# A change to a kernel

A Trainium2 kernel in raw Bass. Each change is traced through the code before it is run; then its result is given, and at the end why.

## The inputs

From the reference program:

~~~python
D_MODEL = 1024
BATCH = 1
SEQ = 512
DEPTH = 1
EPS = 1e-6
N_SUB = 3
D_FF = 2816
CHUNK = 64
HG_HEADS = 4
HG_DK = 128
HG_DV = 128
HG_QK = HG_HEADS * HG_DK
HG_WIDTH = HG_HEADS * HG_DV
GLA_HEADS = 4
GLA_DK = 64
GLA_DV = 128
GLA_K = GLA_HEADS * GLA_DK
GLA_V = GLA_HEADS * GLA_DV
GLA_RANK = 16
GLA_NORMALIZER = 16.0
IN_SPLITS = (HG_QK, HG_QK, HG_WIDTH, HG_WIDTH,
             GLA_K, GLA_K, GLA_V, GLA_V, GLA_RANK,
             D_MODEL, D_MODEL)
IN_WIDTH = sum(IN_SPLITS)
IN_OFFSETS = tuple(int(o) for o in np.cumsum(IN_SPLITS)[:-1])
kernel_name = 'hybrid_hgrn2_gla_macaron_adaln'
_drawn_inputs = setup_inputs
def setup_inputs(seed: int = 0) -> dict:
    key = jax.random.key(seed)
    ks = jax.random.split(key, 20)
    D = D_MODEL
    def w(k, shape, fan_in, s=1.0):
        return jax.random.normal(k, shape, jnp.float32) * (s * fan_in ** -0.5)
    return {
        'x': jax.random.normal(ks[0], (BATCH, SEQ, D), jnp.float32),
        'c': jax.random.normal(ks[1], (BATCH, D), jnp.float32),
        'w_ada': w(ks[2], (DEPTH, D, N_SUB * 3 * D), D, 0.5),
        'b_ada': 0.02 * jax.random.normal(ks[3], (DEPTH, N_SUB * 3 * D), jnp.float32),
        'norm_gains': 1.0 + 0.02 * jax.random.normal(ks[4], (DEPTH, N_SUB, D), jnp.float32),
        'ffn1_w_in': w(ks[5], (DEPTH, D, 2 * D_FF), D),
        'ffn1_w_down': w(ks[6], (DEPTH, D_FF, D), D_FF),
        'w_in_mix': w(ks[7], (DEPTH, D, IN_WIDTH), D),
        'w_gk_up': w(ks[8], (DEPTH, GLA_RANK, GLA_K), GLA_RANK),
        'b_gk_up': 0.1 * jax.random.normal(ks[9], (DEPTH, GLA_K), jnp.float32),
        'lb_logits': 0.5 * jax.random.normal(ks[10], (DEPTH + 1, HG_QK), jnp.float32),
        'hg_norm': 1.0 + 0.02 * jax.random.normal(ks[11], (DEPTH, HG_DV), jnp.float32),
        'gla_norm': 1.0 + 0.02 * jax.random.normal(ks[12], (DEPTH, GLA_DV), jnp.float32),
        'w_up_hg': w(ks[13], (DEPTH, HG_WIDTH, D), HG_WIDTH),
        'w_up_gla': w(ks[14], (DEPTH, GLA_V, D), GLA_V),
        'w_out': w(ks[15], (DEPTH, D, D), D),
        'ffn2_w_in': w(ks[16], (DEPTH, D, 2 * D_FF), D),
        'ffn2_w_down': w(ks[17], (DEPTH, D_FF, D), D_FF),
        'final_norm': 1.0 + 0.02 * jax.random.normal(ks[18], (D,), jnp.float32),
    }
def setup_inputs(seed=0):
    import zlib
    import numpy as np
    out = dict(_drawn_inputs(seed))
    spreads = {}
    factors = {'b_ada': 3.137,
     'norm_gains': 8.0,
     'b_gk_up': 8.0,
     'lb_logits': 8.0,
     'hg_norm': 8.0,
     'gla_norm': 8.0,
     'final_norm': 2.906}
    for name, (base, spread) in spreads.items():
        noise = np.random.default_rng([zlib.crc32(name.encode()), seed]).standard_normal(out[name].shape)
        drawn = base * np.exp(spread * noise) if base else spread * noise
        out[name] = __import__('jax').numpy.asarray(drawn.astype(out[name].dtype))
    for name, factor in factors.items():
        out[name] = (out[name] * factor).astype(out[name].dtype)
    return out
~~~

## The kernel

This version passes the check below. Parts that the changes do not touch are left out, as marked.

~~~python
from contextlib import ExitStack
import concourse.bass as bass
from concourse import mybir
def trunk_program(nc, x, c, w_ada, b_ada, norm_gains, ffn1_w_in, ffn1_w_down, w_in_mix, w_gk_up, b_gk_up,
                  lb_logits, hg_norm, gla_norm, w_up_hg, w_up_gla, w_out, ffn2_w_in, ffn2_w_down,
                  final_norm, out):
    F32, F32R, BF16, I8 = mybir.dt.float32, mybir.dt.float32r, mybir.dt.bfloat16, mybir.dt.int8
    ACT, ALU = mybir.ActivationFunctionType, mybir.AluOpType
    ds = bass.ds
    P = 128
    T = x.shape[1]
    D = x.shape[2]
    DB = D // P
    TT = T // P
    FF = ffn1_w_down.shape[1]
    FB = FF // P
# ... lines 17 to 23 left out
    AW = 512
    LN_FLOOR = 2.0 ** -63
    xv = x[0]
    ada = w_ada[0]
    widths = (512, 512, 512, 512, 256, 256, 512, 512, 16, D, D)
    at = [sum(widths[:i]) for i in range(len(widths))]
# ... lines 30 to 41 left out
    for j, (kind, _, half) in enumerate(MIX):
# ... lines 43 to 45 left out
    with ctx:
        def sb(name, shape, dt=F32):
            return ctx.enter_context(nc.sbuf_tensor(name, shape, dt))
        def sem(name):
            return ctx.enter_context(nc.semaphore(name))
        X = sb("X", [P, DB, T])
        RAW = [sb(f"RAW{s}", [P, UNIT]) for s in range(2)]
        WH = [sb(f"WH{s}", [P, UNIT], F32R) for s in range(2)]
        WL = [sb(f"WL{s}", [P, UNIT], F32R) for s in range(2)]
        S = sb("S", [P, T])
        PT = sb("PT", [P, 124])
        PST = sb("PST", [124, P])
        MOD = sb("MOD", [P, 9 * DB])
        AV = sb("AV", [P, 4, DB])
        GATE = sb("GATE", [P, 3, DB])
        COND = sb("COND", [P, DB])
        IDENT = sb("IDENT", [P, P])
        ONES = sb("ONES", [P, P])
        MASKF = sb("MASKF", [P, 64])
        MASK = sb("MASK", [P, 6, 64], I8)
        MASKD = sb("MASKD", [P, P], I8)
        RST = sb("RST", [P, T], BF16)
        R4 = sb("R4", [P, TT])
        SS = sb("SS", [P, TT])
        SHD = sb("SHD", [P, DB // 2])
        EPST = sb("EPST", [P, 1])
        LB = sb("LB", [P, HEADS])
        OML = sb("OML", [P, HEADS])
        LBD = sb("LBD", [P, HEADS])
# ... lines 75 to 80 stand in the diff
        base = arena_offset(nc, arena)
        def place(name, shape, offset, dt=F32):
            return nc.alloc_sbuf_tensor_at(name, shape, dt, offset=base + offset)
        HO = ARENA
        HH = place("HH", [P, DB, T], HO, F32R)
        HL = place("HL", [P, DB, T], HO + H_BYTES, F32R)
        OUTT = place("OUTT", [P, TT, D], HO)
        UH = place("UH", [P, FB, T], 0, F32R)
        UL = place("UL", [P, FB, T], FB * T * 4, F32R)
        NT = 2 * FB * T * 4 - 8192
        SG = place("SG", [P, 2, T], 2 * FB * T * 4)
        RMS = place("RMS", [P, T], 104448)
        TNH = place("TNH", [P, 4, T // 2], 94208)
        UF = place("UF", [P, FB, T], FB * T * 4)
# ... lines 95 to 101 left out
        LAST_K = (FB - 16, DB)
        LRAW = [place("LRAW0", [P, LAST_K[0], CW], HO + 2 * 2048), place("LRAW1", [P, LAST_K[1], CW], HO)]
        LWH = [place("LWH0", [P, LAST_K[0], CW], HO + 5 * 2048, F32R), place("LWH1", [P, LAST_K[1], CW], HO + 4 * 2048, F32R)]
        LWL = [place("LWL0", [P, LAST_K[0], CW], HO + H_BYTES + 5 * 2048, F32R),
               place("LWL1", [P, LAST_K[1], CW], HO + H_BYTES + 4 * 2048, F32R)]
        ADAW = [[place(f"ADAW{u}{s}", [P, 2, AW], o) for s, o in enumerate(at_)] for u, at_ in enumerate(
# ... lines 108 to 117 stand in the diff
        QHG = place("QHG", [P, HEADS, T], 0)
        KHG = place("KHG", [P, HEADS, T], 8192)
        CHG = place("CHG", [P, HEADS, T], 16384)
# ... lines 121 to 138 left out
        PS = ctx.enter_context(nc.psum_tensor("PS", [P, 8, 512], F32))
# ... lines 140 to 150 left out
        consts = sem("consts")
# ... lines 152 to 158 left out
        av_half = sem("av_half")
        low_in = [sem("low_in0"), sem("low_in1")]
        low_hi, low_lo = sem("low_hi"), sem("low_lo")
# ... lines 162 to 167 stand in the diff
        ssq_done = sem("ssq_done")
        x_ln, x_rms = sem("x_ln"), sem("x_rms")
        av_ready, t_ready = sem("av_ready"), sem("t_ready")
# ... lines 171 to 215 left out
        def rows_of(a):
            return slice(0, P) if a < HEADS else slice(64 * (a % 2), 64 * (a % 2) + 64)
# ... lines 218 to 235 left out
        def half_t(th):
            return slice(th * HT, (th + 1) * HT)
        TAIL_BANK = ((4, 5), (0, 1))
        FIN_BANK = ((2, 3), (6, 7))
        ROW = slice(HT, T)
# ... lines 241 to 254 left out
        def ada_buffer(piece, j):
            return ADAW[1 if piece >= LATE_PIECE else 0][j]
# ... lines 257 to 267 left out
        def _(sp):
            def load(n, nslot, dst_cols, src, wait=None):
                if wait is not None:
# ... lines 271 to 280 left out
            def load_ada0(half):
                for k in range(DB):
                    sp.dma_start(ADA0[:, half, k, :, :], ada_parts[:, k, 0:2, AW * half:AW * (half + 1)])\
# ... lines 284 to 287 left out
            for n, col in ((0, 0), (1, FF)):
                sp.dma_start(raw(n)[:, 0:KH, :], cols(w1, col, 0, KH)).then_inc(low_in[n], 16)
            load_ada0(1)
            for n, col in ((0, 0), (1, FF)):
                sp.dma_start(raw(n)[:, KH:DB, :], cols(w1, col, KH, KH)).then_inc(raw_in[n], 16)
            def load_down(base_n, i, w):
                for q in range(2):
                    for piece, (kb0, nk) in enumerate(((0, 8), (8, 8), (16, FB - 16))):
# ... lines 296 to 303 left out
            for j in range(11):
                n = N_F1DOWN + j
                kb0, nk = ((0, 8), (8, 8), (16, FB - 16))[j % 3]
                load(n, slot(n), raw(n, nk), cols(ffn1_w_down[0], j // 3 * CW, kb0, nk), n - 1)
                if j == 6:
                    sp.wait_ge(unit_done, 2 * NP)
                    sp.dma_start(LRAW[0][:, :, :], cols(ffn1_w_down[0], 3 * CW, 16, FB - 16)).then_inc(last_in, 16)
            wm = w_in_mix[0]
            for j, (kind, col, half) in enumerate(MIX):
                n = N_MIX + j
                width = RANK if kind == "low" else CW
                load(n, slot(n), raw(n, DB, width), cols(wm, col + half * CW, width=width), n - 1)
# ... lines 316 to 335 left out
            def store(t, cs):
                sp.dma_start(out[0, t * P:(t + 1) * P, cs], OUTT[:, t, cs]).then_inc(out_dma, 16)
            sp.wait_ge(fin_a, 2)
            store(0, slice(0, D))
            sp.wait_ge(fin_v, 2)
            store(1, slice(0, D))
            sp.wait_ge(fin_a, 3)
            store(2, slice(0, HEAD))
            sp.wait_ge(fin_v, 3)
            store(3, slice(0, HEAD))
            sp.wait_ge(fin_a, 4)
            store(2, slice(HEAD, D))
            sp.wait_ge(fin_v, 4)
            store(3, slice(HEAD, D))
            sp.wait_ge(out_dma, 16 * 6)
        @block.gpsimd
        def _(pool):
# ... lines 353 to 360 left out
                ins.then_inc(consts, 1)
            done(nc.gpsimd.memset(ONES[:, :], 1.0))
            done(nc.gpsimd.memset(IDENT[:, :], 0.0))
# ... lines 364 to 370 stand in the diff
            done(nc.gpsimd.tensor_copy(MASKD[:, :], IDENT[:, :]))
            done(nc.gpsimd.memset(blocks(RST[:, :], CHUNK)[:, :, 0], 0.0))
            for l, B in enumerate(LEVELS):
# ... lines 374 to 385 left out
            ada_rows = ada.rearrange("(k p) n -> p k n", p=P)
            def load_ada(piece):
                for j in range(4):
                    if piece not in (4, LATE_PIECE):
                        pool.wait_ge(ada_acc, DB * (piece - 1) + 2 * j + 2)
                    pool.dma_start(ada_buffer(piece, j)[:, :, :], ada_rows[:, 2 * j:2 * j + 2, piece * AW:(piece + 1) * AW])\
# ... lines 392 to 399 stand in the diff
            pool.wait_ge(sc_clear, 2)
            for p in range(6):
                cc = PREPS[p]["c"]
# ... lines 403 to 418 left out
            for piece in range(LATE_PIECE, NP + 7):
                load_ada(piece)
        @block.tensor
        def _(pe):
            mm = nc.tensor.matmul
# ... lines 424 to 427 left out
            def three(ps, whi, wlo, ahi, alo, start, stop):
                mm(ps, whi, ahi, start=start, stop=False)
                mm(ps, whi, alo, start=False, stop=False)
                return mm(ps, wlo, ahi, start=False, stop=stop)
            def unit(n, value, banks, ahi, alo, kb0=0, nk=DB, first=True, last=True, wait_h=None,
# ... lines 433 to 435 left out
                for k in range(nk):
                    if before is not None:
                        before(k)
                    if wait_h is not None:
                        pe.wait_ge(h_lo, wait_h + k + 1)
                    for m in range(max(width // P, 1)):
                        w = slice(m * P, min((m + 1) * P, width))
# ... lines 443 to 446 left out
            def unit_x(n, value, banks, ahi, alo, kb0=0, nk=DB, first=True, before=None):
                pe.wait_ge(unit_lo, value)
                whi, wlo = weights(n)
                for m in range(2):
                    for k in range(nk):
                        if m == 1 and before is not None:
                            before(k + 3)
                        w = slice(m * P, (m + 1) * P)
# ... lines 455 to 457 left out
            def unit_v(n, banks, before):
                pe.wait_ge(unit_lo, n + 1)
                whi, wlo = weights(n)
                for t in range(TT):
                    ps = PS[:, banks[t // 2], (t % 2) * CW:(t % 2 + 1) * CW]
                    tok = slice(t * P, (t + 1) * P)
                    for k in range(DB):
                        if k % 4 == 0:
                            before(2 * t + k // 4)
                        mm(ps, HH[:, k, tok], whi[:, k, :], start=k == 0, stop=False)
                        mm(ps, HL[:, k, tok], whi[:, k, :], start=False, stop=False)
                        ins = mm(ps, HH[:, k, tok], wlo[:, k, :], start=False, stop=k == DB - 1)
                ins.then_inc(unit_done, 1)
            def last_unit(e, ahi, alo, kb0, first, sum_at):
                pe.wait_ge(last_lo, e + 1)
                nk = LAST_K[e]
                for th in range(2):
                    for m in range(2):
                        w = slice(m * P, (m + 1) * P)
# ... lines 477 to 485 left out
            def half_sum(g, th):
                ps = PS[:, 7 - th, half_t(th)]
                if th == 0:
                    pe.wait_ge(sacc, SACC_LAST[g] + 8)
                    mm(ps, ONES[:, :], S[:, half_t(th)], start=True, stop=False)
                    pe.wait_ge(sq_ready, 8 + 10 * (g - 1) + 8)
                    mm(ps, ONES[:, :], SG[:, 1, half_t(th)], start=False, stop=True).then_inc(ssq_done, 1)
                else:
                    pe.wait_ge(sacc, SACC_LAST[g] + 10)
                    pe.wait_ge(mod_ready, LATE_PIECE if g == 1 else NP + 7)
                    mm(ps, ONES[:, :], S[:, half_t(th)], start=True, stop=True).then_inc(ssq_done, 1)
            def first_units(n0, banks, g):
                for th in range(2):
                    for u in range(2):
# ... lines 500 to 502 left out
                        for k in range(DB):
# ... lines 504 to 506 left out
                            for m in range(2):
                                w = slice(m * P, (m + 1) * P)
# ... lines 509 to 512 left out
            def sum_squares(g):
                pe.wait_ge(sacc, 9 * g + 9)
                mm(PS[:, 7, :], ONES[:, :], S[:, :], start=True, stop=True).then_inc(ssq_done, 1)
# ... lines 516 to 524 left out
            def normalised(b):
                for t in range(TT):
                    ins = mm(PS[:, TN0_BANK[b], t * P:(t + 1) * P], XST[:, t, b * P:(b + 1) * P], DIAG[:, t, :],
                             start=True, stop=True)
                ins.then_inc(tn_done, 1)
            def ada0_columns(half):
                return [(s, m, DB * s + 4 * half + m) for s in range(2) for m in range(4)]
            def ada0_reduce(half):
# ... lines 533 to 539 stand in the diff
                transpose_x(b)
            pe.wait_ge(cond_ready, 1)
            for k in PE_TERMS[0]:
                pe.wait_ge(ada0_in[k], 16)
                for j, (s, m, col) in enumerate(ada0_columns(0)):
                    mm(PS[:, 6, col:col + 1], ADA0[:, 0, k, s, m * P:(m + 1) * P], COND[:, k:k + 1],
# ... lines 546 to 551 left out
            pe.wait_ge(xready, 3)
            for b in (2, 3):
                normalised(b)
            for t in range(TT):
# ... lines 556 to 565 stand in the diff
                    if k == at:
                        ada_reduce(piece)
                return go
            def first_pair():
                for n in range(2):
                    pe.wait_ge(low_lo, n + 1)
                    whi, wlo = weights(n)
                    for k in range(DB // 2):
# ... lines 574 to 586 left out
                        if n == 1 and k == 3:
                            pe.wait_ge(mod_ready, 2)
                            ada0_reduce(1)
                        pe.wait_ge(h_lo, k + 1)
                        for m in range(2):
                            w = slice(m * P, (m + 1) * P)
                            three(PS[:, 2 * n + m, :], whi[:, k, w], wlo[:, k, w], HH[:, k, :], HL[:, k, :], k == 0, False)
                for n in range(2):
                    pe.wait_ge(unit_lo, n + 1)
                    whi, wlo = weights(n)
                    for k in range(DB // 2, DB):
                        pe.wait_ge(h_lo, k + 1)
                        for m in range(2):
                            w = slice(m * P, (m + 1) * P)
# ... lines 601 to 603 left out
            def down_pair(n0, q, value0, x_value, which, after_first=None, piece0=None):
                banks = (2 * q, 2 * q + 1)
                pe.wait_ge(xready, x_value)
                for piece, (kb0, nk) in enumerate(((0, 8), (8, 8), (16, FB - 16))):
                    if piece == 1:
                        pe.wait_ge(u_lo, 1 + NP * which + 8)
                        pe.wait_ge(u_hi, NP * which + 8)
# ... lines 611 to 617 stand in the diff
                        unit(n0 + piece, value0 + piece, banks, UH, UL, kb0, nk, first=piece == 0, last=piece == 2,
                             before=reducing)
                    if piece == 0 and after_first is not None:
                        after_first()
            def second_pair(which):
                for half in range(2):
# ... lines 624 to 626 left out
                    for k in range(DB):
                        for m in range(2):
                            w = slice(m * P, (m + 1) * P)
# ... lines 630 to 632 left out
            def product(bank, op, bhi, blo, start, signal):
                tile, at_ = op
                for k in range(4):
                    w = slice(4 * P * at_ + P * k, 4 * P * at_ + P * (k + 1))
                    hi, lo = WH[tile][:, w], WL[tile][:, w]
                    for j, (wt, at_tokens) in enumerate(((hi, bhi), (hi, blo), (lo, bhi))):
                        ins = mm(PS[:, bank, ROW], wt, at_tokens[:, k, :], start=start and k == 0 and j == 0,
# ... lines 640 to 676 left out
            for pair in range(3):
                n = N_F1DOWN + 3 * pair
                i, q = divmod(pair, 2)
                down_pair(n, q, n + 1, 8 + 2 * pair - 2, 0, piece0=3 * pair + 2)
            pe.wait_ge(xready, 8 + 2 * 3 - 2)
            for piece in range(2):
                n = N_F1DOWN + 9 + piece
# ... lines 684 to 690 stand in the diff
                        for th in range(2):
                            ins = three(PS[:, 2 + 2 * th + m, half_t(th)], whi[:, k, w], wlo[:, k, w],
                                        UH[:, 8 * piece + k, half_t(th)], UL[:, 8 * piece + k, half_t(th)],
# ... lines 694 to 696 left out
            def score_levels(a, g):
# ... lines 698 to 706 left out
                for j in range(2):
                    l = 2 * g + j
                    for t in range(TT):
                        ins = mm(PS[:, bank, 256 * j + 64 * t:256 * j + 64 * t + 64],
                                 KP[r, l, t * P:(t + 1) * P], QP[r, l, 64 * t:64 * t + 64], start=True, stop=True)
                ins.then_inc(score_done, 1)
            def score_diagonal(a):
# ... lines 714 to 716 left out
                for t in range(TT):
                    tok = slice(t * P, (t + 1) * P)
                    ins = mm(PS[:, 5, tok], k[r, tok], q[r, tok], start=True, stop=True)
                ins.then_inc(score_done, 1)
            def score_far(a):
# ... lines 722 to 725 left out
                for t in range(TT):
                    mm(PS[0:64, 6, 64 * t:64 * t + 64], KL[r, t * P:t * P + 64], QU[r, t * P + 64:(t + 1) * P],
                       start=True, stop=True)
                for j in range(2):
                    ins = mm(PS[:, 6, 256 + P * j:256 + P * (j + 1)], W256[r, 2 * j * P:(2 * j + 1) * P],
# ... lines 731 to 733 left out
                for j in range(2):
                    ins = mm(PS[:, 4, 256 * j:256 * (j + 1)], W512[r, j * P:(j + 1) * P], W512[r, 256:512],
                             start=True, stop=True)
                ins.then_inc(score_done, 1)
            def head_out(a):
# ... lines 739 to 744 left out
                for s in range(TT):
                    ins = mm(PS[:, 7, s * P:T], vv[:, s, hv * P:(hv + 1) * P], SC[:, s * T + s * P:(s + 1) * T],
                             start=s == 0, stop=s == TT - 1)
                ins.then_inc(pv_done, 1)
            def head_norm(a):
                pe.wait_ge(sq_o, a + 1)
                pe.wait_ge(og_done, a + 1)
                mm(PS[:, 7, :], ONES[:, :], norm_in(a)[0], start=True, stop=True).then_inc(n_done, 1)
            def gk_up():
# ... lines 754 to 757 left out
                for g in range(2):
                    ins = mm(PS[:, 6 + g, :], GKW[:, g * P:(g + 1) * P], S[0:RANK, :], start=True, stop=True)
# ... lines 760 to 797 left out
            for pair in range(DB // 2):
# ... lines 799 to 811 left out
                if pair >= 2:
                    pe.wait_ge(mod_ready, LATE_PIECE + 2 * pair - 2)
# ... lines 814 to 897 left out
        def _(act):
            A = nc.scalar.activation
            chain = [0]
            def self_wait(ins):
                chain[0] += 1
                ins.then_inc(act_self, 1)
                act.wait_ge(act_self, chain[0])
# ... lines 905 to 982 left out
            A(COND[:, :], PT[:, PC_C:PC_C + DB], ACT.Silu).then_inc(cond_ready, 1)
# ... lines 984 to 1255 left out
            def decay_gla(g):
# ... lines 1257 to 1263 left out
                A(S[:, :], S[:, :], ACT.Ln, bias=ONES[:, 0:1]).then_inc(gk_ln, 1)
# ... lines 1265 to 1341 left out
        def _(dve):
            V = nc.vector
            chain = [0]
            def self_wait(ins):
                chain[0] += 1
                ins.then_inc(dve_self, 1)
                dve.wait_ge(dve_self, chain[0])
# ... lines 1349 to 1355 left out
            def add_square(b, sq_val, acc_val):
                dve.wait_ge(sq_ready, sq_val)
                dve.wait_ge(sacc, acc_val)
                V.tensor_tensor(S[:, :], S[:, :], SG[:, b % 2, :], ALU.add).then_inc(sacc, 1)
            def clear_s():
                V.memset(S[:, :], 0.0).then_inc(sacc, 1)
            def half_add(b, th, gate):
                V.scalar_tensor_tensor(X[:, b, half_t(th)], PS[:, b - 4 + 2 * th, half_t(th)], GATE[:, gate, b:b + 1],
                                       X[:, b, half_t(th)], ALU.mult, ALU.add).then_inc(xready, 1)
            def normed(g, th, b):
                return TNH[:, (DB * th + b) % 4, :] if g == 1 else TN3[:, b, half_t(th)]
            def half_norm(g, th, b):
# ... lines 1368 to 1370 left out
                V.scalar_tensor_tensor(normed(g, th, b), X[:, b, half_t(th)], AV[:, g, b:b + 1], RMS[:, half_t(th)],
                                       ALU.mult, ALU.mult).then_inc(t_ready, 1)
            def half_lo(g, th, b):
                j = DB * th + b
                dve.wait_ge(h_hi, DB + 2 * DB * (g - 1) + j + 1)
                V.scalar_tensor_tensor(HL[:, b, half_t(th)], normed(g, th, b), MOD[:, 3 * DB * g + b:3 * DB * g + b + 1],
                                       HH[:, b, half_t(th)].bitcast(F32), ALU.add, ALU.subtract).then_inc(h_lo, 1)
# ... lines 1378 to 1381 left out
            def next_lo(n, part):
                half = UNIT // 2
                cut = slice(part * half, (part + 1) * half)
# ... lines 1385 to 1392 left out
            def half_add_square(b, th, sq_val, acc_val):
                dve.wait_ge(sq_ready, sq_val)
                dve.wait_ge(sacc, acc_val)
                V.tensor_tensor(S[:, half_t(th)], S[:, half_t(th)], SG[:, b % 2, half_t(th)], ALU.add).then_inc(sacc, 1)
# ... lines 1397 to 1424 left out
            def scale_vector(g):
                V.scalar_tensor_tensor(AV[:, g, :], MOD[:, 3 * DB * g + DB:3 * DB * g + 2 * DB], 1.0,
                                       PT[:, PC_GAIN + DB * g:PC_GAIN + DB * (g + 1)], ALU.add, ALU.mult).then_inc(av_ready, 1)
# ... lines 1428 to 1433 left out
            def ada_term(k, acc_tile, w, acc_val):
                if k == 0:
                    V.tensor_scalar(acc_tile, w, COND[:, 0:1], None, ALU.mult).then_inc(ada_acc, 1)
                else:
                    dve.wait_ge(ada_acc, acc_val)
                    V.scalar_tensor_tensor(acc_tile, w, COND[:, k:k + 1], acc_tile, ALU.mult, ALU.add).then_inc(ada_acc, 1)
            def ada0_term(half, k):
                dve.wait_ge(ada0_in[DB * half + k], 16)
                w = ADA0[:, half, k, :, :].rearrange("p s c -> p (s c)")
# ... lines 1443 to 1452 stand in the diff
                    return ap.rearrange("p (s b) -> p s b", b=DB)[:, :, 4 * half:4 * half + 4]
                dve.wait_ge(ada_red, 2 * half + 2)
                V.tensor_tensor(part(MOD[:, 0:2 * DB]), part(PS[:, 6, 0:2 * DB]), part(PT[:, PC_BADA:PC_BADA + 2 * DB]),
                                ALU.add).then_inc(mod_ready, 2)
                dve.wait_ge(mod_ready, 2 * half + 2)
                V.scalar_tensor_tensor(AV[:, 0, 4 * half:4 * half + 4], MOD[:, DB + 4 * half:DB + 4 * half + 4], 1.0,
                                       PT[:, PC_GAIN + 4 * half:PC_GAIN + 4 * half + 4], ALU.add, ALU.mult)\
                    .then_inc(av_ready if half else av_half, 1)
            def first_lo(b):
                if b == 0:
                    dve.wait_ge(av_half, 1)
                    self_wait(V.tensor_scalar(TN3[:, 0, :], TN0[:, 0, :], AV[:, 0, 0:1], MOD[:, 0:1], ALU.mult, ALU.add))
# ... lines 1465 to 1467 left out
                else:
                    V.scalar_tensor_tensor(HL[:, b, :], TN3[:, b, :], MOD[:, b:b + 1], HH[:, b, :].bitcast(F32),
                                           ALU.add, ALU.subtract).then_inc(h_lo, 1)
            def first_norm(b):
                dve.wait_ge(xready, b + 1)
                V.scalar_tensor_tensor(TN3[:, b, :], X[:, b, :], AV[:, 0, b:b + 1], RMS0[:, :], ALU.mult, ALU.mult)\
# ... lines 1474 to 1508 left out
            first_lo(5)
            high_split(1)
            first_norm(7)
# ... lines 1512 to 1523 stand in the diff
                                ALU.add).then_inc(mod_ready, 1)
            def first_token_sums():
                sh1 = MOD[:, 0:DB]
# ... lines 1527 to 1529 left out
                for k in range(4):
                    V.scalar_tensor_tensor(TS[:, 1, k, :], n22[:, k, :], sh1[:, 4 + k:5 + k], n12[:, k, :], ALU.add, ALU.subtract)\
                        .then_inc(t_made, 1)
                dve.wait_ge(t_made, 5)
                V.tensor_tensor(TS[:, 2, :, :], n11, TS[:, 1, :, :], ALU.add).then_inc(t_made, 1)
                dve.wait_ge(t_made, 6)
                for k in range(4):
                    V.scalar_tensor_tensor(TS[:, 3, k, :], n21[:, k, :], sh1[:, 4 + k:5 + k], TS[:, 2, k, :], ALU.add,
                                           ALU.subtract).then_inc(t_made, 1)
            def token_sums():
                sh3 = MOD[:, 6 * DB:7 * DB]
# ... lines 1541 to 1544 left out
                for k in range(4):
                    V.scalar_tensor_tensor(TS[:, 1, k, :], n22[:, k, :], SHD[:, k:k + 1], n12[:, k, :], ALU.add, ALU.subtract)\
                        .then_inc(t_made, 1)
                for k in range(4):
                    dve.wait_ge(t_made, 12 + k)
                    V.scalar_tensor_tensor(TS[:, 2, k, :], n11[:, k, :], sh3[:, k:k + 1], TS[:, 1, k, :], ALU.add, ALU.add)\
                        .then_inc(t_made, 1)
                for k in range(4):
                    dve.wait_ge(t_made, 16 + k)
                    V.scalar_tensor_tensor(TS[:, 3, k, :], n21[:, k, :], sh3[:, 4 + k:5 + k], TS[:, 2, k, :], ALU.add,
# ... lines 1555 to 1560 left out
            def up_times_gate(which, i, ps, to):
# ... lines 1562 to 1564 left out
                V.tensor_tensor(to, gate, ps, ALU.mult).then_inc(umul_done, 1)
# ... lines 1566 to 1573 left out
            def weight_sums(n, u, raw_val, after=True):
# ... lines 1575 to 1580 left out
                V.tensor_tensor(s1, a21, a22, ALU.add).then_inc(s_made, 1)
# ... lines 1582 to 1588 left out
            def sums_lo(which, u, j):
                dve.wait_ge(op_hi, 3 * u + 1 + 2 * j)
                tile = first_at(which) if j == 0 else 1 - first_at(which)
                w = slice(8 * P * (1 - j), 8 * P * (2 - j))
# ... lines 1593 to 1598 left out
            def last_quarter_lo(which, n, half, value):
                dve.wait_ge(unit_hi, value)
                w = slice(4 * P * (2 + half), 4 * P * (3 + half))
# ... lines 1602 to 1609 left out
            def close_c22(which, i, half):
                dve.wait_ge(prod, 6 * seven(which, i, half) + 5)
                V.tensor_tensor(PS[:, 4 * half + 3, ROW], P5[:, half, :], PS[:, 4 * half + 2, ROW], ALU.add)\
# ... lines 1613 to 1684 left out
            def add_to_x(i, b, bank, gate, x_val=None):
                if isinstance(i, int):
                    xb, gg = X[:, 4 * i + b, :], GATE[:, gate, 4 * i + b:4 * i + b + 1]
                else:
                    xb = X[:, ds(4 * i + b, 1), :].rearrange("p a t -> p (a t)")
                    gg = GATE[:, gate, ds(4 * i + b, 1)]
                V.scalar_tensor_tensor(xb, PS[:, bank, :], gg, xb, ALU.mult, ALU.add).then_inc(xready, 1)
            def down(base_n, i, gate, sq0, sacc0, half0, last=False, ada=False, qs=(0, 1)):
# ... lines 1693 to 1698 stand in the diff
                                if m == 0 and q == 1:
                                    dve.wait_ge(unit_half, half0 + i + 1)
                                else:
                                    dve.wait_ge(unit_done, 6 * i + n + 1)
                                add_to_x(i, b, b, gate)
                                add_square(b, sq0 + 4 * i + b + 1, sacc0 + 4 * i + b)
                        if not (last and q == 1 and piece >= 1):
                            nxt = (piece + 2) % 3
# ... lines 1707 to 1723 stand in the diff
            dve.wait_ge(mod_ready, LATE_PIECE)
            scale_vector(1)
            dve.wait_ge(av_ready, 2)
# ... lines 1727 to 1729 left out
            dve.wait_ge(mod_ready, LATE_PIECE)
            self_wait(V.tensor_copy(GATE[:, 1, :], MOD[:, 5 * DB:6 * DB]))
            def decays(p):
                k, cc = PREPS[p]["k"], PREPS[p]["c"]
                if p < HEADS:
                    dve.wait_ge(mix_evac, PREP_NEEDS[p])
                    V.tensor_scalar(k, k, OML[:, p:p + 1], None, ALU.mult)
# ... lines 1737 to 1739 left out
                V.tensor_tensor_scan(cc, RST[:, :], cc, 0.0, ALU.mult, ALU.add).then_inc(cum, 1)
# ... lines 1741 to 1752 left out
                self_wait(V.tensor_tensor(GT[:, 1, 1:7:5], t1[:, 2:6:3], t1[:, 3:5], ALU.add))
                V.tensor_tensor(GT[:, 1, 0:8:7], GT[:, 1, 1:7:5], t1[:, 1:7:5], ALU.add).then_inc(gtab, 1)
            def decayed(p):
# ... lines 1756 to 1758 left out
                V.tensor_tensor(QU[:, :], QU[:, :], q, ALU.mult).then_inc(prep, 1)
                V.tensor_tensor(KL[:, :], KL[:, :], k, ALU.mult).then_inc(prep, 1)
                for l, B in enumerate(LEVELS):
# ... lines 1762 to 1764 left out
                    V.tensor_tensor(qp, qp, blocks(q, B)[:, :, h:B], ALU.mult).then_inc(prep, 1)
                    dve.wait_ge(exps, 10 * p + 5 + l)
                    kp = blocks(KP[:, l, :], B)[:, :, 0:h]
                    V.tensor_tensor(kp, kp, blocks(k, B)[:, :, 0:h], ALU.mult).then_inc(prep, 1)
                dve.wait_ge(exps, 10 * p + 3)
                dve.wait_ge(prep, 18 * p + 2)
                for src, c0 in ((KL, 0), (QU, 2)):
                    for j in range(2):
                        cs = slice(4 * j + c0, 4 * j + c0 + 2)
                        ins = V.tensor_tensor(blocks(W256[:, :], CHUNK)[:, cs, :], blocks(src[:, :], CHUNK)[:, cs, :],
                                              FT[:, 0, cs].unsqueeze(2).to_broadcast([P, 2, CHUNK]), ALU.mult)
                    ins.then_inc(prep, 1)
                for src, c0 in ((KL, 0), (QU, 4)):
                    cs = slice(c0, c0 + 4)
                    V.tensor_tensor(blocks(W512[:, :], CHUNK)[:, cs, :], blocks(src[:, :], CHUNK)[:, cs, :],
                                    FT[:, 1, cs].unsqueeze(2).to_broadcast([P, 4, CHUNK]), ALU.mult).then_inc(prep, 1)
# ... lines 1781 to 1797 left out
            def gate_out(a):
                dve.wait_ge(sq_o, a + 1)
                dve.wait_ge(mix_evac, G_NEEDS[a])
                V.tensor_tensor(GO[:, a, :], GO[:, a, :], PS[:, 7, :], ALU.mult).then_inc(og_done, 1)
            def finish(a):
# ... lines 1803 to 1805 left out
                V.scalar_tensor_tensor(GO[:, a, :], GO[:, a, :], gain, norm_in(a)[1], ALU.mult, ALU.mult).then_inc(yf_ready, 1)
# ... lines 1807 to 1810 left out
            def decay_gla(g):
                cc = CGL[:, g, :]
                dve.wait_ge(gk_abs, g + 1)
                V.tensor_scalar(cc, PS[:, 6 + g, :], PT[:, PC_BGK + g:PC_BGK + g + 1], 0.0, ALU.add, ALU.min).then_inc(gk_sub, 1)
# ... lines 1815 to 1818 left out
                self_wait(V.tensor_scalar(cc, cc, 1.0 / 16.0, None, ALU.mult))
# ... lines 1820 to 1843 left out
            for pair in range(DB // 2):
                for b in range(3):
# ... lines 1846 to 1851 left out
                    if b == 2:
                        dve.wait_ge(unit_done, n + 1)
                        dve.wait_ge(sig_done, 1 + 2 * pair + 2)
                        for br in range(2):
                            V.tensor_tensor(RG[br][:, :, :], RG[br][:, :, :], PS[:, 4 + 2 * br:6 + 2 * br, :],
                                            ALU.mult).then_inc(merge, 1)
                        dve.wait_ge(merge, 1 + 3 * pair + 2)
                        V.tensor_tensor(RG[0][:, :, :], RG[0][:, :, :], RG[1][:, :, :], ALU.add).then_inc(merge, 1)
# ... lines 1860 to 1866 left out
            for pair in range(3):
# ... lines 1868 to 1884 left out
                if pair == 1:
                    add_ada_bias(NP + 6)
                    dve.wait_ge(mod_ready, NP + 7)
                    self_wait(V.tensor_scalar(GATE[:, 2, :], MOD[:, 8 * DB:9 * DB], 0.5, None, ALU.mult))
            V.tensor_tensor(SHD[:, :], MOD[:, 6 * DB + 4:7 * DB], MOD[:, 6 * DB:6 * DB + 4], ALU.subtract).then_inc(shift_diff, 1)
# ... lines 1890 to 1896 left out
            def tail_add(b, th):
                V.scalar_tensor_tensor(X[:, b, half_t(th)], PS[:, FIN_BANK[th][b - 6], half_t(th)], GATE[:, 2, b:b + 1],
                                       X[:, b, half_t(th)], ALU.mult, ALU.add).then_inc(xready, 1)
            def tail_gain(b, th):
                dve.wait_ge(xready, 28 + b + 1 + 2 * th)
                V.tensor_scalar(YF[b % 2][:, half_t(th)], X[:, b, half_t(th)], PT[:, PC_FINAL + b:PC_FINAL + b + 1], None,
                                ALU.mult).then_inc(fin_y, 1)
            def tail_square(th):
                dve.wait_ge(sq_ready, 28 + 7 + 2 * th)
                dve.wait_ge(sacc, 30 + 6 + th)
                V.tensor_tensor(S[:, half_t(th)], S[:, half_t(th)], SG[:, 0, half_t(th)], ALU.add).then_inc(sacc, 1)
            def tail_scale(th):
                t = 2 * th + 1
                dve.wait_ge(fin_r, 1 + th)
                V.tensor_scalar(OUTT[:, t, 0:6 * P], OUTT[:, t, 0:6 * P], R4[:, t:t + 1], None, ALU.mult).then_inc(fin_v, 1)
# ... lines 1912 to 1952 left out
~~~

## The check

Each version is built for the chip and then run in the instruction-level simulator with its race detector on. The run must end, and the outputs must be finite and agree with the reference within bounds. A version can fail by a data race, a semaphore race, a deadlock, NaN or inf, wrong values, a read of memory that it has not written, or a refusal by the build. The simulator fills memory that was never written with NaN and refuses most reads of bytes that still belong to an earlier tile. The race detector takes semaphore waits and drains, with what follows from them, as order. Queue order serves between TensorE's matmuls and transposes, except in the row-tile case below; on another engine it does not order a compute instruction's write after an earlier compute instruction's read, whatever the distance. It also counts as data races, when nothing orders them, two engines on one PSUM bank and 32-partition quadrant, reads included; two matmuls from different row tiles of one tiling mode into one bank and quadrant; and two Pool instructions in which different Q7 cores both read or both write the same 16 partitions, the cores being counted from each operand's start partition. A wait on an engine's compute instruction covers its earlier compute instructions. Most reads of SBUF or PSUM bytes last written under another tensor's name are refused, padding included.

## Change 1, to the kernel above

~~~diff
--- before.py
+++ after.py
@@ -75,6 +75,7 @@
         GT = sb("GT", [P, 2, NC])
         FT = sb("FT", [P, 2, NC])
         GKW = sb("GKW", [RANK, 256])
+        GSEL = sb("GSEL", [P, 4])
         H_BYTES = DB * T * 4
         ARENA = 106496
         arena = sb("arena", [P, (ARENA + 2 * H_BYTES) // 4])
@@ -108,10 +109,12 @@
             ((94208, 98304, HO + H_BYTES, HO + H_BYTES + 4096), (32768, 36864, 40960, 45056)))]
         LATE_PIECE = 13
         YF = [place(f"YF{s}", [P, T], 94208 + 2048 * s) for s in range(2)]
-        ACC = place("ACC", [P, AW], 102400)
+        ACC = [place("ACC0", [P, AW], 102400), place("ACC1", [P, AW], HO + H_BYTES + 8192)]
+        FOLD_IN = place("FOLD_IN", [P, 4, P], HO)
+        FOLD = place("FOLD", [P, P], HO + 2048)
         ADA0 = place("ADA0", [P, 2, DB, 2, AW], 0)
         XST = place("XST", [P, TT, D], 65536)
-        ACC0 = [place("ACC0a", [P, 2 * AW], NT), place("ACC0b", [P, 2 * AW], 2 * FB * T * 4)]
+        ACC_FIRST = [place("ACC_FIRSTa", [P, 2 * AW], NT), place("ACC_FIRSTb", [P, 2 * AW], 2 * FB * T * 4)]
         TN0 = place("TN0", [P, DB, T], HO + H_BYTES)
         RMS0 = place("RMS0", [P, T], HO + H_BYTES + (DB - 1) * T * 4)
         DIAG = place("DIAG", [P, TT, P], 104448)
@@ -162,6 +165,7 @@
         ada_in = [sem(f"ada_in{s}") for s in range(4)]
         ada_acc = sem("ada_acc")
         ada_red = sem("ada_red")
+        fold_in, half_fold, folded = sem("fold_in"), sem("half_fold"), sem("folded")
         mod_ready = sem("mod_ready")
         xready = sem("xready")
         sq_ready, sacc = sem("sq_ready"), sem("sacc")
@@ -364,7 +368,12 @@
             done(nc.gpsimd.memset(EPST[:, :], EPS))
             done(nc.gpsimd.memset(GT[:, :, :], 0.0))
             done(nc.gpsimd.memset(RST[:, :], 1.0))
+            nc.gpsimd.memset(GSEL[:, :], 0.0).then_inc(folded, 1)
             pool.wait_ge(consts, cn[0])
+            for g in range(4):
+                pool.wait_ge(folded, g + 1)
+                nc.gpsimd.memset(GSEL[32 * g:32 * g + 32, g:g + 1], 1.0).then_inc(folded, 1)
+            pool.wait_ge(folded, 5)
             done(nc.gpsimd.affine_select(out=IDENT[:, :], in_=IDENT[:, :], compare_op=ALU.not_equal, fill=1.0,
                                          base=0, pattern=[[-1, P]], channel_multiplier=1))
             pool.wait_ge(consts, cn[0])
@@ -392,8 +401,24 @@
                         .then_inc(ada_in[j], 16)
             pool.wait_ge(unit_done, 2 * NP)
             pool.wait_ge(u_lo, 1 + NP)
+            def fold_rows(piece):
+                pool.wait_ge(ada_acc, DB * (piece + 1))
+                if piece > 4:
+                    pool.wait_ge(folded, piece + 1)
+                for g in range(4):
+                    pool.dma_start(FOLD_IN[32 * g:32 * g + 32, :, :].rearrange("r q m -> r (q m)"),
+                                   ACC[piece % 2][:, g * P:(g + 1) * P]).then_inc(fold_in, 16)
+                pool.wait_ge(fold_in, 64 * (piece - 3))
+                nc.gpsimd.tensor_tensor(FOLD_IN[:, 0:2, :], FOLD_IN[:, 0:2, :], FOLD_IN[:, 2:4, :], ALU.add).then_inc(half_fold, 1)
+                pool.wait_ge(half_fold, piece - 3)
+                if piece > 4:
+                    pool.wait_ge(ada_red, piece)
+                nc.gpsimd.tensor_tensor(FOLD[:, :], FOLD_IN[:, 0, :], FOLD_IN[:, 1, :], ALU.add).then_inc(folded, 1)
+            load_ada(4)
             for piece in range(4, LATE_PIECE):
-                load_ada(piece)
+                if piece + 1 < LATE_PIECE:
+                    load_ada(piece + 1)
+                fold_rows(piece)
             pool.wait_ge(h_lo, 3 * DB)
             nc.gpsimd.memset(SC[:, :], 0.0).then_inc(sc_clear, 1)
             nc.gpsimd.memset(KP[:, :, :], 0.0).then_inc(sc_clear, 1)
@@ -533,7 +558,7 @@
                 pe.wait_ge(ada_acc, 16 * half + 16)
                 for s, m, col in ada0_columns(half):
                     whole = not PE_TERMS[half]
-                    ins = mm(PS[:, 6, col:col + 1], ACC0[half][:, AW * s + m * P:AW * s + (m + 1) * P],
+                    ins = mm(PS[:, 6, col:col + 1], ACC_FIRST[half][:, AW * s + m * P:AW * s + (m + 1) * P],
                              ONES[:, 0:1], start=whole, stop=whole or (s, m) == (1, 3))
                 ins.then_inc(ada_red, 2)
             for b in (0, 1, 2):
@@ -556,10 +581,14 @@
                 ins = mm(PS[:, 3, t * P:(t + 1) * P], ONES[:, :], DIAG[:, t, :], start=True, stop=True)
             ins.then_inc(spread_done, 1)
             def ada_reduce(piece):
+                pe.wait_ge(mod_ready, piece)
+                if piece < LATE_PIECE:
+                    pe.wait_ge(folded, 5 + piece - 3)
+                    mm(PS[:, 6, 0:4], FOLD[:, :], GSEL[:, :], start=True, stop=True).then_inc(ada_red, 1)
+                    return
                 pe.wait_ge(ada_acc, DB * (piece + 1))
-                pe.wait_ge(mod_ready, piece)
                 for m in range(4):
-                    ins = mm(PS[:, 6, m:m + 1], ACC[:, m * P:(m + 1) * P], ONES[:, 0:1], start=True, stop=True)
+                    ins = mm(PS[:, 6, m:m + 1], ACC[0][:, m * P:(m + 1) * P], ONES[:, 0:1], start=True, stop=True)
                 ins.then_inc(ada_red, 1)
             def ada_reduce_at(at, piece):
                 def go(k):
@@ -611,7 +640,7 @@
                     if piece == 2:
                         pe.wait_ge(u_lo, 1 + NP * (which + 1))
                         pe.wait_ge(u_hi, NP * (which + 1))
-                    reducing = ada_reduce_at(4, piece0 + piece) if piece0 is not None and piece0 + piece >= 4 else None
+                    reducing = ada_reduce_at(6 if piece < 2 else 5, piece0 + piece) if piece0 is not None and piece0 + piece >= 4 else None
                     if piece == 2 and q == 1:
                         unit_x(n0 + piece, value0 + piece, banks, UH, UL, kb0, nk, first=False, before=reducing)
                     else:
@@ -684,7 +713,7 @@
                 pe.wait_ge(unit_lo, n + 1)
                 whi, wlo = weights(n)
                 for k in range(DB):
-                    if k == 4:
+                    if k == 6:
                         ada_reduce(LATE_PIECE - 2 + piece)
                     for m in range(2):
                         w = slice(m * P, (m + 1) * P)
@@ -1443,10 +1472,10 @@
                 skipped = len(PE_TERMS[half])
                 before = 16 * half + 2 * skipped + 2 * sum(1 for j in range(k) if j not in PE_TERMS[half])
                 if k == 0:
-                    V.tensor_scalar(ACC0[half][:, :], w, COND[:, 0:1], None, ALU.mult).then_inc(ada_acc, 2 + 2 * skipped)
+                    V.tensor_scalar(ACC_FIRST[half][:, :], w, COND[:, 0:1], None, ALU.mult).then_inc(ada_acc, 2 + 2 * skipped)
                 else:
                     dve.wait_ge(ada_acc, before)
-                    V.scalar_tensor_tensor(ACC0[half][:, :], w, COND[:, k:k + 1], ACC0[half][:, :], ALU.mult, ALU.add)\
+                    V.scalar_tensor_tensor(ACC_FIRST[half][:, :], w, COND[:, k:k + 1], ACC_FIRST[half][:, :], ALU.mult, ALU.add)\
                         .then_inc(ada_acc, 2)
             def vectors0(half):
                 def part(ap):
@@ -1512,12 +1541,15 @@
             first_lo(6)
             first_lo(7)
             def ada_piece(piece):
-                dve.wait_ge(ada_red, piece)
+                if piece >= LATE_PIECE:
+                    dve.wait_ge(ada_red, piece)
+                elif piece > 5:
+                    dve.wait_ge(fold_in, 64 * (piece - 5))
                 for k in range(DB):
                     j = k // 2
                     if k % 2 == 0:
                         dve.wait_ge(ada_in[j], 16 * (piece - 3))
-                    ada_term(k, ACC[:, :], ada_buffer(piece, j)[:, k % 2, :], DB * piece + k)
+                    ada_term(k, ACC[piece % 2 if piece < LATE_PIECE else 0][:, :], ada_buffer(piece, j)[:, k % 2, :], DB * piece + k)
             def add_ada_bias(piece):
                 dve.wait_ge(ada_red, piece + 1)
                 V.tensor_tensor(MOD[:, 4 * piece:4 * piece + 4], PS[:, 6, 0:4], PT[:, PC_BADA + 4 * piece:PC_BADA + 4 * piece + 4],
@@ -1693,6 +1725,13 @@
                 for q in qs:
                     for piece in range(3):
                         n = base_n + 3 * q + piece
+                        ahead = 4 + 6 * i + 3 * q + piece if ada else 0
+                        if ahead > 5:
+                            add_ada_bias(ahead - 2)
+                            if ahead < 8:
+                                cs = slice(4 * ahead - 24, 4 * ahead - 20)
+                                dve.wait_ge(mod_ready, ahead - 1)
+                                self_wait(V.tensor_scalar(GATE[:, 0, cs], MOD[:, 2 * DB:3 * DB][:, cs], 0.5, None, ALU.mult))
                         if piece == 2:
                             for m in range(2):
                                 b = 2 * q + m
@@ -1707,17 +1746,11 @@
                             size = (FB - 16) * CW if nxt == 2 and not (q == 1 and piece > 0) else UNIT
                             split_lo(n + 2, 6 * i + n + 3, 6 * i + n + 1, size)
                         if ada:
-                            ahead = 4 + 6 * i + 3 * q + piece
-                            if ahead > 4:
-                                add_ada_bias(ahead - 1)
-                            if ahead in (5, 6):
-                                cs = slice(4 * ahead - 20, 4 * ahead - 16)
-                                dve.wait_ge(mod_ready, ahead)
-                                self_wait(V.tensor_scalar(GATE[:, 0, cs], MOD[:, 2 * DB:3 * DB][:, cs], 0.5, None, ALU.mult))
                             ada_piece(ahead)
             clear_s()
             for i in range(2):
                 down(N_F1DOWN, i, 0, 8, 10, 0, ada=True, qs=(0, 1) if i == 0 else (0,))
+            add_ada_bias(LATE_PIECE - 2)
             last_split_lo(0)
             split_lo(N_MIX, N_MIX + 1, N_MIX - 1)
             add_ada_bias(LATE_PIECE - 1)
~~~

### Trace

1. The diff, hunk by hunk.
 - New SBUF tensor `GSEL` [128,4] fp32, 16 bytes per partition.
 - `ACC` becomes a pair: ACC0 at 102400 and ACC1 at HO+H_BYTES+8192. `FOLD_IN` is at HO, `FOLD` at HO+2048. The old `ACC0` list is renamed `ACC_FIRST`.
 - Semaphores `fold_in`, `half_fold`, `folded`.
 - Pool memsets on `GSEL`.
 - Pool `fold_rows`, with `load_ada` issued one piece ahead.
 - PE `ada0_reduce` uses the new name.
 - PE `ada_reduce` takes one matmul from `FOLD` for pieces 4 to 12, into bank 6.
 - The reduce position moves to k=6 or k=5, in `down_pair` and in the last loop.
 - DVE `ada0_term` uses the new name.
 - DVE `ada_piece` has new waits and alternates `ACC`.
 - DVE `down` moves the bias and `GATE` work to the start of an iteration, two pieces behind.
 - `add_ada_bias(LATE_PIECE - 2)` is added after `down`.

2. Layout. T=512, DB=8, FB=22, so H_BYTES=16384, and one HH or HL block is 2048 bytes. FOLD_IN is 4·128·4=2048 bytes, HO..HO+2048; FOLD is HO+2048..2560. LRAW0 is HO+4096..10240 and LWH0 HO+10240..16384, so both are clear. ADAW[0][2] and [3] fill HL bytes 0..8192, ACC1 8192..10240, LWL0 10240..16384: adjacent, no overlap. LRAW1, LWH1 and LWL1 do overlap, but they have K=DB, not ffn1's six-block remainder, so they belong to a later product. ACC0 ends at 104448, where RMS starts. Growth outside the arena is 16 bytes.

3. Do the old readers of HH and HL finish first? Pool waits `unit_done, 2 * NP` and `u_lo, 1 + NP` before its first load. Both waits come before the fold DMAs. DVE writes ACC1 at piece 5 only after `ada_in[0]` reaches 32, which follows those Pool waits. ACC0 at piece 4 likewise follows `ada_in[0]` at 16, so dropping the old `ada_red` wait there exposes nothing in the printed lines. Lines 95 to 101 are left out; the verdict does not use them.

4. GSEL. The full memset raises `folded` to 1. Each column memset waits `g + 1`, and the last brings 5, which Pool awaits. Different Q7 cores touch the same partitions in the full memset and in those starting at 32g, but the waits order them. The selectors are not passed to `done`, so `cn[0]` is unchanged.

5. Fold DMA. The destination is `FOLD_IN[32 * g:32 * g + 32, :, :]` viewed as [32,512]; the source is [128,128]. Could this mismatch break it? Both hold 16384 elements. Streamed in order, source row p lands at row p//4, block p%4. The view merges q and m, which are contiguous; the partition stays dim 0 on both sides. The Trainium skill's DMA page chooses the engine count from each side's own slowest dim, here 32 and 128, and reports copies whose sides are split differently. It does not state the builder's shape test for this form, so a small risk remains. No cast and no PSUM is involved.

6. Arithmetic. Pool adds blocks 2:4 to 0:2, then block 0 to block 1, so FOLD row 32g+r holds the sum of four rows of column group g. `mm(PS[:, 6, 0:4], FOLD, GSEL)` gives out[m,g] as the sum over rows 32g..32g+31. That is the old column sum in the same columns. Pool operands are SBUF fp32, and the in-place output matches its first input exactly.

7. Counts at piece 4. Initial work leaves `ada_acc`=32, `ada_red`=4, `mod_ready`=4. Piece 4 brings `ada_acc` to 40. `fold_rows(4)` waits 40, then `fold_in` 64, then `half_fold` 1, and raises `folded` to 6. `ada_reduce(4)` waits `mod_ready` 4 and `folded` 5+4-3=6. It signals `ada_red` 5, and `add_ada_bias(4)` waits 5.
 Piece 5: the fold waits `folded` 6, so FOLD_IN has been read; then `fold_in` 128; then `ada_red` 5, so PE has read FOLD. It raises `folded` to 7, which reduce 5 awaits.
 Piece 12: `ada_acc` 104, `folded` 13, `fold_in` 576, `half_fold` 9, `ada_red` 12, then `folded` 14. All agree.

8. Can `fold_in` be met by mixed increments? Four DMAs share it, and the Trainium skill's DMA page warns about partial counts from two DMAs in flight. Only the full 64 of a piece is awaited, and the next four are issued only after `folded` advanced past that wait. No mixing is possible. `ada_in[j]` also has one load in flight: load 6 waits `ada_acc` 40+2j+2, when DVE has finished with that buffer.

9. ACC reuse. Piece 6 rewrites ACC0 after `fold_in` 64·1, when all four reads of piece 4 are complete. Piece 7 waits 128 for ACC1; piece 12 waits 448, the total after piece 10. Piece 13 returns to ACC0 and waits `ada_red` 13, which follows reduce 12 and hence fold 12's reads. Names match between writers and readers.

10. Deadlock trace, early trips. DVE iteration n carries `ahead`=n+4, and PE places reduce p in unit p-2. At n=0 DVE splits unit 2, then computes piece 4. At n=1 it splits unit 3 and computes piece 5; load 5 was issued before fold 4 and waits only for piece 4's terms. At n=2 it waits reduce 4, which is inside unit 2 at k=5. Unit 2's weights and piece 4's fold are already available. Bias 4 then permits reduce 5 in unit 3.

11. Middle and last trips. At n=5, bias 7 waits reduce 7 in `unit_x`. `before(k + 3)` meets 5 at m=1, k=2, so the call occurs once. At n=8, bias 10 waits reduce 10 in unit 8, at k=5 of six. After `down`, bias 11 waits reduce 11 in unit 9, whose weights came from iteration 7. Then `split_lo(N_MIX, ...)` can follow unit 9. Bias 12 waits reduce 12 in unit 10, which needs `mod_ready` 12 (given by bias 11) and `folded` 14. Pool never waits for a reduce later than the preceding piece. No cycle appears.

12. GATE timing. At `ahead`=6, bias 4 makes `mod_ready` 5, and cs=0:4 takes MOD columns 16..20. That precedes the first `add_to_x` in the same iteration. At `ahead`=7, cs=4:8 takes columns 20..24. Both use `self_wait`, and blocks 4 to 7 are read later. Bias 11 and 12 leave `mod_ready` at 13, as `LATE_PIECE` requires.

13. Bank 6. Reduce p+1 waits `mod_ready` p+1, after DVE read result p. `half_sum` uses bank 6 at th=1 only after `mod_ready` 13. The 4-column matmul starts and stops its own group in a bank no down pair uses.

14. The next writers of HH blocks 0 and 1 and HL block 4 are the g=1 normalisation. It depends on `half_sum`, issued on PE after reduce 12. That reduce waited `folded` 14, covering the fold DMAs and Pool reads; `ssq_done` covers PE's read of FOLD. HL follows `h_hi`. This closes that reuse.

15. No printed line yields a fault. The riskiest new access is the rewrite of `ACC[piece % 2]` beside the fold DMA, closed by `dve.wait_ge(fold_in, 64 * (piece - 5))`. FOLD reuse closes through `pool.wait_ge(ada_red, piece)`. The remaining doubts are the unequal DMA shapes at the build and the left-out placements. The forecast is a pass.

Verdict before the run: it passes the check (chance of passing: 83 in 100).

### Result

The version passed the check. It also gave the right result on a Trainium2 chip.

## Why change 1 passed

A near version failed with a data race:

~~~text
RaceCondition: Serialization hazard (Pool instruction with Q7 core 0 writing SBUF partitions 32-47 then Pool instruction with Q7 core 2 writing SBUF partitions 32-47): the earlier instruction is Pool instruction #12 and engine Pool is only synchronized with Pool instructions through #10 when the current instruction issues; two Q7 cores both reading, or both writing, the same 16 SBUF partitions at the same time can corrupt data and hang the Pool engine (seen on trn2 hardware). Make the Pool engine wait for the earlier instruction's completion before it issues the current one.
Earlier instruction:
[cut]
~~~

From that version to this one:

~~~diff
--- before.py
+++ after.py
@@ -371,7 +371,8 @@
             nc.gpsimd.memset(GSEL[:, :], 0.0).then_inc(folded, 1)
             pool.wait_ge(consts, cn[0])
-            pool.wait_ge(folded, 1)
             for g in range(4):
+                pool.wait_ge(folded, g + 1)
                 nc.gpsimd.memset(GSEL[32 * g:32 * g + 32, g:g + 1], 1.0).then_inc(folded, 1)
+            pool.wait_ge(folded, 5)
             done(nc.gpsimd.affine_select(out=IDENT[:, :], in_=IDENT[:, :], compare_op=ALU.not_equal, fill=1.0,
                                          base=0, pattern=[[-1, P]], channel_multiplier=1))
@@ -404,5 +405,5 @@
                 pool.wait_ge(ada_acc, DB * (piece + 1))
                 if piece > 4:
-                    pool.wait_ge(folded, piece)
+                    pool.wait_ge(folded, piece + 1)
                 for g in range(4):
                     pool.dma_start(FOLD_IN[32 * g:32 * g + 32, :, :].rearrange("r q m -> r (q m)"),
~~~

The easiest place to break was the `GSEL` setup on Pool. The settled rule counts Q7 cores from each operand's start partition. The memset of `GSEL[32 * g:32 * g + 32, g:g + 1]` at g=1 writes partitions 32-47 with core 0. The `affine_select` on `IDENT[:, :]` starts at partition 0, so its core 2 writes 32-47. The tensors differ, but the message bars two cores writing the same 16 partitions unordered.

The near version waited only `pool.wait_ge(folded, 1)`, which covers the full `GSEL` memset. Its message has core 0, then core 2, on 32-47, with Pool synchronized only through #10. Likely #10 is the full memset, #12 the g=1 memset, and the later one the `affine_select`. Here `pool.wait_ge(folded, 5)` covers all four selector memsets before it. The loop's first wait, at 1, also orders the full memset before them.

The second hunk matters too. Setup leaves `folded` at 5, so the near version's `pool.wait_ge(folded, piece)` was already met at piece 5. Its DMAs could overwrite `FOLD_IN` while the last add of piece 4 read it (not run; the message stops earlier). `piece + 1` waits for 6, which that add brings.

The trace in hindsight. The forecast was right. Step 4 decided most of it: it saw the clash of cores and that Pool awaits 5, but named only the full memset as the partner, not the `affine_select` that this wait guards. Step 7 closed the `FOLD_IN` reuse with 6.

Step 2 is false in "LRAW1, LWH1 and LWL1 do overlap": LWH1 covers HO+8192 to HO+16384 and meets none of the new buffers. LRAW1 meets `FOLD_IN` and `FOLD`, and LWL1 meets ACC1.

Step 14 rested on left-out lines, as the `half_sum` call is not printed. The result settles step 5's doubt about the DMA view at the build and shows no fault from the left-out placements.

To carry over. When Pool memsets starting at partition 32g are added, check the next Pool instruction starting at 0, even on another tensor, for a wait covering the last of them. When setup increments share a semaphore with a loop, add them to the loop's counts.
